# A change to a kernel

A Trainium2 kernel in raw Bass. Each change is traced through the code before it is run; then its result is given, and at the end why.

## The inputs

From the reference program:

~~~python
D_MODEL = 1024
BATCH = 1
SEQ = 512
DEPTH = 2
GRID_W = 64
CTX_LEN = 256
EPS = 1e-6
ADA_SCALE = 0.5
HEAD_DIM = 128
BLOCK = 128
A_Q_HEADS = 8
A_KV_HEADS = 2
A_REP = A_Q_HEADS // A_KV_HEADS
WINDOW = 128
B_Q_HEADS = 8
B_KV_HEADS = 2
B_REP = B_Q_HEADS // B_KV_HEADS
ROPE_THETA = 10000.0
A_Q = A_Q_HEADS * HEAD_DIM
A_KV = A_KV_HEADS * HEAD_DIM
B_Q = B_Q_HEADS * HEAD_DIM
B_KV = B_KV_HEADS * HEAD_DIM
ATTN_SPLITS = [A_Q, A_KV, A_KV, A_Q, B_Q, B_KV, B_KV, B_Q]
ATTN_IN = sum(ATTN_SPLITS)
ATTN_WIDTH = A_Q + B_Q
D_INNER = 2 * D_MODEL
SSM_HEAD_DIM = 64
SSM_HEADS = D_INNER // SSM_HEAD_DIM
SSM_GROUPS = 8
D_STATE = 128
D_CONV = 3
SSM_CHUNK = 128
CONV_DIM = D_INNER + 2 * SSM_GROUPS * D_STATE
SSM_SPLITS = [D_INNER, CONV_DIM, 2 * SSM_HEADS]
SSM_IN = sum(SSM_SPLITS)
kernel_name = "hybrid_ctx_prefix_attn_ssd_backbone"
_drawn_inputs = setup_inputs
def setup_inputs(seed: int = 0) -> dict:
    key = jax.random.key(seed)
    ks = jax.random.split(key, 24)
    na = (DEPTH + 1) // 2
    ns = DEPTH // 2
    nrm = lambda k, shape, scale: jax.random.normal(k, shape, jnp.float32) * scale
    dt0 = jnp.exp(jax.random.uniform(ks[16], (ns, 2, SSM_HEADS), jnp.float32, math.log(1e-3), math.log(1e-1)))
    return {
        "x": nrm(ks[0], (BATCH, SEQ, D_MODEL), 1.0),
        "c": nrm(ks[1], (BATCH, D_MODEL), 1.0),
        "ctx": nrm(ks[2], (BATCH, CTX_LEN, D_MODEL), 1.0),
        "c_ctx": nrm(ks[3], (D_MODEL,), 1.0),
        "w_ada": nrm(ks[4], (DEPTH, D_MODEL, 3 * D_MODEL), ADA_SCALE * D_MODEL ** -0.5),
        "b_ada": nrm(ks[5], (DEPTH, 3 * D_MODEL), 0.01),
        "norm_pre": 1.0 + nrm(ks[6], (DEPTH, D_MODEL), 0.05),
        "norm_post": 1.0 + nrm(ks[7], (DEPTH, D_MODEL), 0.05),
        "attn_w_in": nrm(ks[8], (na, D_MODEL, ATTN_IN), D_MODEL ** -0.5),
        "attn_w_out": nrm(ks[9], (na, ATTN_WIDTH, D_MODEL), ATTN_WIDTH ** -0.5),
        "attn_sink": nrm(ks[10], (na, A_Q_HEADS), 0.5),
        "attn_q_norm": 1.0 + nrm(ks[11], (na, HEAD_DIM), 0.05),
        "attn_k_norm": 1.0 + nrm(ks[12], (na, HEAD_DIM), 0.05),
        "ssm_w_in": nrm(ks[13], (ns, D_MODEL, SSM_IN), D_MODEL ** -0.5),
        "ssm_conv_w": nrm(ks[14], (ns, D_CONV, CONV_DIM), D_CONV ** -0.5),
        "ssm_conv_b": nrm(ks[15], (ns, CONV_DIM), 0.01),
        "ssm_dt_bias": dt0 + jnp.log(-jnp.expm1(-dt0)),
        "ssm_a_log": jnp.log(jax.random.uniform(ks[17], (ns, 2, SSM_HEADS), jnp.float32, 1.0, 16.0)),
        "ssm_d": 1.0 + nrm(ks[18], (ns, SSM_HEADS), 0.1),
        "ssm_norm": 1.0 + nrm(ks[19], (ns, D_INNER), 0.05),
        "ssm_w_out": nrm(ks[20], (ns, D_INNER, D_MODEL), D_INNER ** -0.5),
    }
def setup_inputs(seed=0):
    import zlib
    import numpy as np
    out = dict(_drawn_inputs(seed))
    spreads = {}
    factors = {'b_ada': 2.812,
     'norm_post': 2.793,
     'attn_sink': 8.0,
     'attn_q_norm': 8.0,
     'attn_k_norm': 8.0,
     'ssm_conv_b': 8.0,
     'ssm_d': 4.044,
     'ssm_norm': 4.054}
    for name, (base, spread) in spreads.items():
        noise = np.random.default_rng([zlib.crc32(name.encode()), seed]).standard_normal(out[name].shape)
        drawn = base * np.exp(spread * noise) if base else spread * noise
        out[name] = __import__('jax').numpy.asarray(drawn.astype(out[name].dtype))
    for name, factor in factors.items():
        out[name] = (out[name] * factor).astype(out[name].dtype)
    return out
~~~

## The kernel

This version passes the check below. Parts that the changes do not touch are left out, as marked.

~~~python
import concourse.bass as bass
from concourse import mybir
from contextlib import ExitStack
P = 128
D_MODEL, SEQ, CTX = 1024, 512, 256
TOK = CTX + SEQ
TT = TOK // P
CT = CTX // P
KT = D_MODEL // P
EPS = 1e-6
HEADS = 16
GROUPS = 4
SCALE = P ** -0.5
NR = 4
# ... lines 15 to 17 left out
SSM_GROUPS = 8
SSM_HEADS = 32
GH = SSM_HEADS // SSM_GROUPS
HD = 64
GW = GH * HD
LT = SEQ // P
DIRS = 2
# ... lines 25 to 32 left out
R_LOG, R_EA, R_WE, R_DEC, R_D = 0, 4, 8, 13, 18
TAB_ROWS = 19
STEPS = 5
# ... lines 36 to 38 left out
def build(nc, io):
    f32, f32r = mybir.dt.float32, mybir.dt.float32r
    ALU, ACT, AX = mybir.AluOpType, mybir.ActivationFunctionType, mybir.AxisListType
    PE_, V_, A_, G_ = nc.tensor, nc.vector, nc.scalar, nc.gpsimd
    ds = bass.ds
    keep = ExitStack()
    def sbuf(stack, name, shape, dt=f32):
        return stack.enter_context(nc.sbuf_tensor(name, shape, dt))
    def psum(name, shape):
        return keep.enter_context(nc.psum_tensor(name, shape, f32))
    def sem(name):
        return keep.enter_context(nc.semaphore(name))
    def f(ap):
        return ap.bitcast(f32)
    wraw = sbuf(keep, "wraw", [P, NR, KT, P])
    whi = sbuf(keep, "whi", [P, 2, KT, P], f32r)
# ... lines 55 to 135 left out
    for name, n in (("U", 3 * TOK + SEQ), ("sz", LT * GW), ("E", DIRS * GH * P), ("y1", 2 * GW), ("y2", GW),
                    ("y3", GW), ("yg", GW)):
        places[name] = x1flat[:, at:at + n]
        at += n
    U, sz, E, y1, y2, y3, yg = places.values()
    U = [U[:, i * TOK:min((i + 1) * TOK, 3 * TOK + SEQ)] for i in range(4)]
    with ExitStack() as s:
        rows1 = sbuf(s, "rows1", [P, NROWS - 8])
        TAB = sbuf(s, "TAB", [P, TAB_ROWS, 2 * SSM_HEADS])
        GP = sbuf(s, "GP", [P, TAB_ROWS, DIRS, GH])
        acu = sbuf(s, "acu", [P, TT, 2 * SSM_HEADS])
        ahi = sbuf(s, "ahi", [P, TT, 2 * SSM_HEADS], f32r)
        alo = sbuf(s, "alo", [P, TT, 2 * SSM_HEADS], f32r)
        aghi = sbuf(s, "aghi", [P, LT, DIRS, GH], f32r)
        aglo = sbuf(s, "aglo", [P, LT, DIRS, GH], f32r)
        trir = sbuf(s, "trir", [P, DIRS, P], f32r)
        onesr = sbuf(s, "onesr", [P, P], f32r)
        negr = sbuf(s, "negr", [P, DIRS, P], f32r)
        convh = sbuf(s, "convh", [P, 4 * 32])
        normh = sbuf(s, "normh", [P, 16])
        gtap = sbuf(s, "gtap", [P, 4, 4])
        gnorm = sbuf(s, "gnorm", [P, 2])
        xt = sbuf(s, "xt", [P, TT, GW])
        xthi = sbuf(s, "xthi", [P, LT, GW], f32r)
        xtlo = sbuf(s, "xtlo", [P, LT, GW], f32r)
        bthi = sbuf(s, "bthi", [P, TT, P], f32r)
        btlo = sbuf(s, "btlo", [P, TT, P], f32r)
        bfhi = sbuf(s, "bfhi", [P, 2, SEQ], f32r)
        bflo = sbuf(s, "bflo", [P, 2, SEQ], f32r)
        xw = sbuf(s, "xw", [P, 2, DIRS * GW])
        xwhi = sbuf(s, "xwhi", [P, 2, DIRS * GW], f32r)
        xwlo = sbuf(s, "xwlo", [P, 2, DIRS * GW], f32r)
        hcur = sbuf(s, "hcur", [P, DIRS * GW])
        hdec = sbuf(s, "hdec", [P, DIRS * GW])
        Hhi = sbuf(s, "Hhi", [P, LT, DIRS, GW], f32r)
        Hlo = sbuf(s, "Hlo", [P, LT, DIRS, GW], f32r)
        Wm = sbuf(s, "Wm", [P, GH * P])
# ... lines 173 to 179 stand in the diff
        ynm = sbuf(s, "ynm", [P, GW])
        yvv = sbuf(s, "yvv", [P, 2])
        yrs = sbuf(s, "yrs", [P, 2])
        YT = sbuf(s, "YT", [P, 2, SEQ])
    ph.close()
    ph = ExitStack()
    X2 = sbuf(ph, "X2", [P, TT, D_MODEL])
    with ExitStack() as s:
        Y1hi = sbuf(s, "Y1hi", [P, HEADS, SEQ], f32r)
        Y1lo = sbuf(s, "Y1lo", [P, HEADS, SEQ], f32r)
        Y1raw = sbuf(s, "Y1raw", [P, 2, SEQ])
        Yo1 = sbuf(s, "Yo1", [P, LT, D_MODEL])
        grow1 = sbuf(s, "grow1", [P, D_MODEL])
        junk3 = sbuf(s, "junk3", [P, 512])
        dg1 = sbuf(s, "dg1", [P, KT, P])
    s_small = sem("small_loaded")
    s_x = [sem(f"x_loaded{t}") for t in range(TT)]
    s_w = [sem(f"raw_weights_loaded{i}") for i in range(NR)]
    s_const = sem("constants_made")
    s_whi, s_wlo, s_wused = sem("weight_hi"), sem("weight_lo"), sem("weight_used")
    s_ada = sem("modulation_tile_done")
    s_c = sem("silu_c_step")
    s_mod = sem("modulation_columns")
    s_gain = sem("gain_columns")
    s_ssq, s_var, s_rstd = sem("sum_of_squares"), sem("variance"), sem("rstd")
    s_xn = sem("x_normed")
    s_xt, s_hs, s_hh, s_hl = sem("x_transposed"), sem("h_scaled"), sem("h_hi"), sem("h_lo")
    s_qc, s_ql, s_gc, s_gl = sem("q_ctx_proj"), sem("q_lat_proj"), sem("g_ctx_proj"), sem("g_lat_proj")
    s_rope = sem("rope_step")
    s_qhi, s_qlo = sem("q_hi"), sem("q_lo")
# ... lines 210 to 240 left out
    W_SSM = W_DT + 1
    W_OUT1 = W_SSM + 4 + 6 * SSM_GROUPS - 4
    USES_SSM = [n + 2 * KT // NR for n in USES_OUT0]
    TRI_STEPS = 11
    Q_OUT1 = W_OUT1 - W_SSM
    USES_OUT1 = [n + Q_OUT1 // 3 for n in USES_SSM[:3]] + [USES_SSM[3] + 1]
# ... lines 247 to 263 left out
    s_st, s_hd, s_hc, s_Hh, s_Hl = (sem("state_added"), sem("state_decayed"), sem("state_new"), sem("state_hi"),
                                    sem("state_lo"))
    s_r, s_e, s_ed, s_wm, s_m, s_mh, s_ml = (sem("log_decays"), sem("decays"), sem("decays_dt"), sem("decays_summed"),
                                             sem("cb_decayed"), sem("cb_decayed_hi"), sem("cb_decayed_lo"))
    s_yd, s_y1, s_y2, s_y3, s_yy = sem("y_chunk"), sem("y_off_scaled"), sem("y_diag_d"), sem("y_off_sum"), sem("y_sum")
    s_xD, s_yg, s_yq, s_yv, s_yr, s_yn = (sem("x_d"), sem("y_gated1"), sem("y_squares"), sem("y_variance"),
# ... lines 270 to 280 left out
    ybank = (psS[:, 0:512], psS[:, 512:1024])
# ... lines 282 to 289 left out
    def _(sp):
# ... lines 291 to 293 left out
        for t in range(NR):
            sp.dma_start(wraw[:, t], io["w_ada"][0, t]).then_inc(s_w[t], 16)
        for t in range(TT):
            sp.dma_start(X0[:, t, :], io["xc"][t]).then_inc(s_x[t], 16)
        for t in range(NR, ADA_EARLY):
            sp.wait_ge(s_ada, 2 * (t - NR + 1))
            sp.dma_start(wraw[:, t % NR], io["w_ada"][0, t]).then_inc(s_w[t % NR], 16)
# ... lines 301 to 304 left out
        def w_in_load(u):
            sp.dma_start(wraw[:, u % 2], io["w_in"][u]).then_inc(s_w[u % 2], 16)
        def late_load(n):
            sp.wait_ge(s_ada, 2 * (ADA_EARLY - 2 + n + 1))
            sp.dma_start(wraw[:, 2 + n % 2], io["w_ada_late"][n]).then_inc(s_w[2 + n % 2], 16)
# ... lines 310 to 327 left out
        def head_loads(j):
            for c in range(2):
                sp.wait_ge(s_wlo, W_HEAD0 + 2 * (j - 1) + c + 1)
                sp.dma_start(wraw[:, c], io["w_in"][NW_KV + 2 * j + c]).then_inc(s_w[c], 16)
# ... lines 332 to 336 left out
        for c in (2, 3):
            if c == 2:
                sp.wait_ge(s_ada, 4 * ADA)
            sp.dma_start(wraw[:, c], io["w_out0"][c]).then_inc(s_w[c], 16)
# ... lines 341 to 344 left out
        for c in range(2):
            sp.wait_ge(s_wlo, W_OUT0 - 2 + c + 1)
            sp.dma_start(wraw[:, c], io["w_out0"][c]).then_inc(s_w[c], 16)
# ... lines 348 to 353 left out
        for c in range(NR, 2 * KT):
            sp.wait_ge(s_wlo, W_OUT0 + c - NR + 1)
            sp.dma_start(wraw[:, c % NR], io["w_out0"][c]).then_inc(s_w[c % NR], 16)
        sp.wait_ge(s_wlo, W_OUT0 + 2 * KT)
        sp.dma_start(wraw[:, NR - 1, :, 0:2 * SSM_HEADS], io["w_dt"]).then_inc(s_w[NR - 1], 16)
        def tile_load(q, q3):
            sp.wait_ge(s_wlo, W_SSM + q - 2 if not (isinstance(q, int) and q < 3) else W_OUT0 + 2 * KT - 3 + q)
            sp.dma_start(wraw[:, q3], io["w_ssm"][q]).then_inc(s_w[q3], 16)
# ... lines 362 to 364 left out
        for t in range(LT):
            sp.dma_start(io["x1_spill"][t], X1[:, CT + t, :]).then_inc(s_x1s, 16)
# ... lines 367 to 383 left out
        def out1_load(c):
            if c < NR - 1:
                sp.wait_ge(s_wlo, W_OUT1 - 2 + c)
            elif c == NR - 1:
                sp.wait_ge(s_wlo, W_DT + 1)
            else:
                sp.wait_ge(s_wlo, W_OUT1 + c - NR + 1)
            sp.dma_start(wraw[:, c % NR], io["w_out1"][c]).then_inc(s_w[c % NR], 16)
# ... lines 392 to 403 left out
    def window(b, banded):
        if b < CT:
            lo = hi = 0
        elif banded:
            lo, hi = max(0, b - CT - 1), min(LT, b - CT + 2)
# ... lines 409 to 436 left out
    def _(act):
        def weight_hi(tile, par, slot, use):
            w = 2 * tile + par
            act.wait_ge(s_w[slot], 16 * use)
            free_hi_lo(act, w, par, tile)
            A_.activation(whi[:, par], wraw[:, slot], ACT.Copy).then_inc(s_whi, 1)
# ... lines 443 to 450 left out
        for t in range(TT):
            A_.activation(X0[:, t, :], X0[:, t, :], ACT.Copy, scale=rstd[:, 0, t:t + 1]).then_inc(s_xn, 1)
# ... lines 453 to 474 left out
        def q_hi(e, par):
            act.wait_ge(s_rope, e + 1)
            A_.activation(Qhi[:, par, :], QR[:], ACT.Copy).then_inc(s_qhi, 1)
# ... lines 478 to 486 left out
        for g in range(GROUPS):
# ... lines 488 to 495 left out
            A_.activation(TH[:, 0:CTX], psC[:, 0:CTX], ACT.Copy).then_inc(s_thc, 1)
            act.wait_ge(s_gl, g + 1)
            A_.activation(TH[:, CTX:TOK], psL[1][:, :], ACT.Copy).then_inc(s_thl, 1)
            weight_hi(g + 1, 1, 1, USES_ADA + g + 2)
            act.wait_ge(s_vt, g + 1)
            A_.activation(Vhi[:, :, g * P:(g + 1) * P], psT[:, 0:TOK].rearrange("p (t d) -> p t d", t=TT),
                          ACT.Copy).then_inc(s_vhi, 1)
# ... lines 503 to 506 left out
            A_.activation(Khi[:, g, :], QR[:], ACT.Copy).then_inc(s_qhi, 1)
# ... lines 508 to 514 left out
        def attention(r, last):
            for s in range(SLOTS + 3):
# ... lines 517 to 532 left out
                if 1 <= s <= SLOTS:
# ... lines 534 to 538 left out
                    A_.activation(PThi[:, a // P:TT, (pb % 2) * P:(pb % 2 + 1) * P],
                                  psT[:, a:TOK].rearrange("p (t q) -> p t q", q=P), ACT.Copy).then_inc(s_pth, 1)
# ... lines 541 to 564 left out
        for nh in range(2):
            for c in range(KT):
# ... lines 567 to 569 left out
                if nh == 0:
                    for k in (2 * c, 2 * c + 1):
                        act.wait_ge(s_yld[k % 2], 16 * (k // 2 + 1))
                        A_.activation(Yhi[:, k, :], Yraw[:, k % 2, :], ACT.Copy).then_inc(s_yh, 1)
                        if 1 <= k < HEADS - 1:
                            y_load(k + 1)
                if nh == 0 and c in (5, 7):
                    v = (c - 5) // 2
                    act.wait_ge(s_gr4, KT * (v + 1))
                    A_.activation(grow[:, v, :], psT[:, :], ACT.Copy).then_inc(s_gre, 1)
# ... lines 580 to 591 left out
        for t in range(TT):
            A_.activation(XN[:, t, :], X1[:, t, :], ACT.Copy, scale=rstd[:, 2, t:t + 1]).then_inc(s_xn, 1)
# ... lines 594 to 603 left out
        def ssm_hi(q, q3, q2):
            act.wait_ge(s_w[q3], 16 * (USES_SSM[q3] + 1) + 16 * q)
            A_.activation(whi[:, q2], wraw[:, q3], ACT.Copy).then_inc(s_whi, 1)
        act.wait_ge(s_w[NR - 1], 16 * (USES_SSM[NR - 1] + 1))
        out_chunk_done(act, 2 * KT - 2)
        A_.activation(whi[:, 0, :, 0:H2_], wraw[:, NR - 1, :, 0:H2_], ACT.Copy).then_inc(s_whi, 1)
        out_chunk_done(act, 2 * KT - 1)
        ssm_hi(0, 0, 1)
# ... lines 612 to 618 left out
        A_.activation(ahi[:], dt_a, ACT.Copy).then_inc(s_aa, 1)
# ... lines 620 to 623 left out
        A_.activation(acu[:], cF, ACT.Copy)
        A_.activation(TAB[:, R_EA:R_EA + LT, :], cF[:, CT:TT, :], ACT.Exp)
        for i in range(STEPS):
# ... lines 627 to 647 left out
        ssm_hi(0, 1, 0)
        for i in range(4):
# ... lines 650 to 652 left out
            if i < 2:
                ssm_hi(0 if i == 0 else 1, (2 + i) % 3, (1 + i) % 2)
            elif i == 2:
                ssm_hi(1, 1, 1)
            else:
                ssm_hi(1, 2, 0)
            conv_tanh(0, i, first=i == 0)
        def squares(g, c):
            act.wait_ge(s_yg, LT * g + c + 1)
            A_.activation(y1[:, 0:GW], yg, ACT.Square, accum_out=yss[:, 0:1]).then_inc(s_yq, 1)
        def y_norm(g, c):
            act.wait_ge(s_yr, LT * g + c + 1)
            A_.activation(ynm[:], yg, ACT.Copy, scale=yrs[:, 0:1]).then_inc(s_yn, 1)
        def y_out(g, c):
# ... lines 667 to 670 left out
            for i in range(2):
                last = A_.activation(YT[:, i, c * P:(c + 1) * P], psV[:, i * P:(i + 1) * P], ACT.Copy,
                                     scale=gnorm[:, i:i + 1])
            last.then_inc(s_yte, 1)
        def decays(g, c):
# ... lines 676 to 678 left out
            for d in range(DIRS):
                for h in range(GH):
                    x = slice((d * GH + h) * P, (d * GH + h + 1) * P)
                    last = A_.activation(E[:, x], psT[:, x], ACT.Exp, bias=GP[:, R_LOG + c, d, h:h + 1])
            last.then_inc(s_e, 1)
        def weighted_hi(g, i):
            act.wait_ge(s_xw, STEPS * g + i + 1)
            A_.activation(xwhi[:, i % 2], xw[:, i % 2], ACT.Copy).then_inc(s_xwh, 1)
        def cb_hi(g, c):
            act.wait_ge(s_m, LT * g + c + 1)
            if c:
                act.wait_ge(s_yd, LT * g + c)
            A_.activation(Mhi[:], Mf[:], ACT.Copy).then_inc(s_mh, 1)
        def ssd(g, last):
            G = g + 1
            ps = psT[:, 0:TOK].rearrange("p (t d) -> p t d", t=TT)
            for i in range(3):
                act.wait_ge(s_tx, 3 * g + i + 1)
                A_.activation(xt[:, :, i * P:(i + 1) * P] if i < 2 else bthi[:], ps, ACT.Copy).then_inc(s_txe, 1)
            act.wait_ge(s_txe, 3 * g + 2)
            A_.activation(xthi[:], xt[:, CT:TT, :], ACT.Copy).then_inc(s_txh, 1)
            weighted_hi(g, 0)
            weighted_hi(g, 1)
            act.wait_ge(s_zc, 2 * g + 1)
            if not last:
                ssm_hi(2 * g + 2, 0, 1)
            act.wait_ge(s_u, 4 * g + 4)
            A_.activation(bfhi[:, 0, :], U[2][:, CTX:TOK], ACT.Copy)
            A_.activation(bfhi[:, 1, :], U[3], ACT.Copy).then_inc(s_bfh, 1)
            act.wait_ge(s_zc, 2 * g + 2)
# ... lines 709 to 720 stand in the diff
                    weighted_hi(g, i + 2)
                if i:
# ... lines 723 to 728 stand in the diff
                if i == 2:
                    cb_hi(g, 0)
                if i == 3:
                    decays(g, 1)
                if i == 4 and not last:
                    conv_lat(G, 0)
            if not last:
                conv_ctx(G, 1)
                conv_tanh(G, 0)
                ssm_hi(2 * g + 2, 2, 1)
            for c in range(LT):
                if c < LT - 1:
                    cb_hi(g, c + 1)
                if c < LT - 2:
                    decays(g, c + 2)
                if c == 1 and not last:
                    conv_lat(G, 1)
                    ssm_hi(2 * g + 3, 0, 0)
                if c == 2 and not last:
                    conv_ctx(G, 2)
                    conv_tanh(G, 1)
                if c == 3 and not last:
                    conv_lat(G, 2)
                    ssm_hi(2 * g + 3, 1, 1)
                if c:
                    y_out(g, c - 1)
                squares(g, c)
                y_norm(g, c)
            if not last:
                conv_tanh(G, 2)
                conv_lat(G, 3)
            y_out(g, LT - 1)
            if not last:
                ssm_hi(2 * g + 3, 2, 0)
# ... lines 763 to 774 left out
        for nh in range(2):
            for c in range(KT):
                i = nh * KT + c
                if i >= 2:
                    act.wait_ge(s_w[i % NR], 16 * (USES_OUT1[i % NR] + i // NR + 1))
                    out1_chunk_done(act, i - 2)
                    A_.activation(whi[:, (W_OUT1 + i) % 2], wraw[:, i % NR], ACT.Copy).then_inc(s_whi, 1)
                if nh == 0:
                    for k in (2 * c, 2 * c + 1):
                        act.wait_ge(s_y1ld[k % 2], 16 * (k // 2 + 1))
                        A_.activation(Y1hi[:, k, :], Y1raw[:, k % 2, :], ACT.Copy).then_inc(s_yh, 1)
                        if 1 <= k < HEADS - 1:
                            y1_load(k + 1)
                if nh == 0 and c == 5:
                    act.wait_ge(s_gr1, KT)
                    A_.activation(grow1[:], psT[:, :], ACT.Copy).then_inc(s_gre1, 1)
# ... lines 791 to 797 left out
    def _(dve):
        dve.wait_ge(s_c, 1)
        V_.scalar_tensor_tensor(csilu[:], cth[:], 1.0, csilu[:], ALU.add, ALU.mult).then_inc(s_c, 1)
        def modulation(n, v, slot, tile):
            if n:
                dve.wait_ge(s_ada, n)
            V_.tensor_tensor_reduce(out=product[:], in0=wraw[:, slot].rearrange("p a b -> p (a b)"),
                                    in1=csilu[:, v, :], scale=0.5, scalar=0.0, op0=ALU.mult, op1=ALU.add,
                                    accum_out=mod[:, tile, v:v + 1]).then_inc(s_ada, 1)
        dve.wait_ge(s_c, 2)
        for t in range(ADA_EARLY):
            if t == ADA_EARLY // 2:
                dve.wait_ge(s_ssq, TT)
                V_.tensor_scalar(vvar[:, 0, 0:TT], ssq[:, 0, 0:TT], 1.0 / D_MODEL, EPS, ALU.mult,
                                 ALU.add).then_inc(s_var, 1)
            dve.wait_ge(s_w[t % NR], 16 * (t // NR + 1))
# ... lines 814 to 816 left out
        V_.tensor_tensor(mod[:, 0:ADA_EARLY, :], mod[:, 0:ADA_EARLY, :],
                         bcast2(col("b_ada", 0, ADA_EARLY), ADA_EARLY), ALU.add).then_inc(s_mod, 1)
        dve.wait_ge(s_mod, 1)
        V_.scalar_tensor_tensor(gain[:, 0], mod[:, KT:2 * KT, :], 1.0, bcast2(col("pre", 0, KT), KT),
                                ALU.add, ALU.mult).then_inc(s_gain, 1)
# ... lines 822 to 827 left out
        def rope(e):
# ... lines 829 to 835 left out
            V_.tensor_tensor(x, T1[:], T2[:], ALU.add).then_inc(s_rope, 1)
        def variance(u, factor=1.0):
            dve.wait_ge(s_nq, u + 1)
            V_.tensor_scalar(vq[:], psV[:, 0:TT], factor / P, factor * EPS, ALU.mult,
                             ALU.add).then_inc(s_vq, 1)
        def gate(e, par, part):
            if part == 0:
                dve.wait_ge(s_thc, e + 1)
                V_.scalar_tensor_tensor(SG[:, par, 0:CTX], TH[:, 0:CTX], 1.0, psC[:, 0:CTX], ALU.add,
                                        ALU.mult).then_inc(s_sgc, 1)
            else:
                dve.wait_ge(s_thl, e + 1)
                V_.scalar_tensor_tensor(SG[:, par, CTX:TOK], TH[:, CTX:TOK], 1.0, psL[1][:, :], ALU.add,
# ... lines 849 to 851 left out
        def late_modulation(n0, n1):
            for n in range(n0, n1):
                dve.wait_ge(s_w[2 + n % 2], 16 * (USES_ADA + n // 2 + 1))
# ... lines 855 to 878 left out
        V_.tensor_tensor(mod[:, ADA_EARLY:2 * ADA, :], mod[:, ADA_EARLY:2 * ADA, :],
                         bcast2(col("b_ada", ADA_EARLY, ADA_LATE), ADA_LATE), ALU.add).then_inc(s_adal, 1)
# ... lines 881 to 883 left out
        def attention(r, last):
            for s in range(SLOTS + 3):
# ... lines 886 to 907 left out
                if s < SLOTS:
                    hs, b = s // BLOCKS, s % BLOCKS
                    if hs < 2:
                        dve.wait_ge(s_es, 2 * BLOCKS * r + s + 1)
                        dve.wait_ge(s_ex, n + 1)
                        V_.tensor_tensor(eall[:, p], esum[:, p], esink[:, p], ALU.add).then_inc(s_ea, 1)
# ... lines 914 to 966 left out
        V_.tensor_tensor(ssq[:, 3, 0:TT], ssq[:, 1, 0:TT], ssq[:, 2, 0:TT], ALU.add).then_inc(s_var, 1)
        dve.wait_ge(s_var, 2)
        V_.tensor_scalar(vvar[:, 1, 0:TT], ssq[:, 3, 0:TT], 1.0 / D_MODEL, EPS, ALU.mult, ALU.add).then_inc(s_var, 1)
# ... lines 970 to 972 left out
        for t in range(TT):
            V_.scalar_tensor_tensor(Yo[:, t, :], Yo[:, t, :], rstd[:, 1, t:t + 1], grow[:, int(t < CT), :],
# ... lines 975 to 978 left out
            V_.tensor_tensor(X1[:, t, :], X1[:, t, :], Yo[:, t, :], ALU.add).then_inc(s_res, 1)
        dve.wait_ge(s_ssq, TT + TT)
        V_.tensor_scalar(vvar[:, 2, 0:TT], ssq[:, 0, 0:TT], 1.0 / D_MODEL, EPS, ALU.mult, ALU.add).then_inc(s_var, 1)
        V_.scalar_tensor_tensor(gain[:, 1], mod[:, ADA + KT:ADA + 2 * KT, :], 1.0, bcast2(col("pre", KT, KT), KT),
                                ALU.add, ALU.mult).then_inc(s_gain, 1)
# ... lines 984 to 998 left out
        V_.tensor_tensor(dt_x, psL[0][:, 0:TT * H2_].rearrange("p (t h) -> p t h", t=TT), rows_b(rows1[:, H2_:2 * H2_]),
                         ALU.add).then_inc(s_dt, 1)
# ... lines 1001 to 1003 left out
        V_.tensor_scalar(dt_u, dt_e, 1.0, None, ALU.add).then_inc(s_dt, 1)
        dve.wait_ge(s_dt, 5)
        V_.scalar_tensor_tensor(dt_e, dt_u, -1.0, dt_e, ALU.add, ALU.subtract).then_inc(s_ny, 1)
# ... lines 1007 to 1012 left out
        V_.scalar_tensor_tensor(dt_x, dt_x, 0.0, dt_l, ALU.max, ALU.add).then_inc(s_ny, 1)
# ... lines 1014 to 1016 left out
        V_.tensor_copy(TAB[:, R_D, 0:SSM_HEADS], rows1[:, 2 * H2_:2 * H2_ + SSM_HEADS])
        V_.memset(TAB[:, R_D, SSM_HEADS:H2_], 0.0)
# ... lines 1019 to 1025 left out
        V_.tensor_tensor(TAB[:, R_LOG:R_LOG + LT, :], dt_u[:, CT:TT, :], acu[:, CT:TT, :], ALU.subtract)
        dve.wait_ge(s_cum, 4)
        for i in range(STEPS):
# ... lines 1029 to 1033 left out
        def outer_taps(g, i, u, ps, n, mid, step, done, k):
            dve.wait_ge(mid, k + 1)
            V_.scalar_tensor_tensor(u[:, 1:n], ps[:, 0:n - 1], tap(0, i), u[:, 1:n], ALU.mult, ALU.add).then_inc(step, 1)
            dve.wait_ge(step, k + 1)
            V_.scalar_tensor_tensor(u[:, 0:n - 1], ps[:, 1:n], tap(2, i), u[:, 0:n - 1], ALU.mult,
                                    ALU.add).then_inc(done, 1)
# ... lines 1040 to 1043 left out
        def silu(g, i):
            dve.wait_ge(s_cth, 4 * g + i + 1)
            V_.scalar_tensor_tensor(U[i], CTH[:, 0:SEQ if i == 3 else TOK], 1.0, U[i], ALU.add, ALU.mult).then_inc(s_u, 1)
# ... lines 1047 to 1057 left out
        def variance1(g, c):
            dve.wait_ge(s_yq, LT * g + c + 1)
            V_.tensor_scalar(yvv[:, 0:1], yss[:, 0:1], 0.25 / GW, EPS, ALU.mult, ALU.add).then_inc(s_yv, 1)
        def by_head(ap, n):
            return ap.rearrange("p (h x) -> p h x", x=n)
        def per_head(ap, d0, d1, n):
            return ap.rearrange("p d h -> p (d h)")[:, d0 * GH:d1 * GH].unsqueeze(2).broadcast_to([P, (d1 - d0) * GH, n])
        dve.wait_ge(s_cum, 5)
        def weighted_lo(g, i):
            dve.wait_ge(s_xwh, STEPS * g + i + 1)
            V_.tensor_tensor(xwlo[:, i % 2], xw[:, i % 2], f(xwhi[:, i % 2]), ALU.subtract).then_inc(s_xwl, 1)
        def decay_sum(g, c):
            dve.wait_ge(s_e, LT * g + c + 1)
            V_.tensor_tensor(Wm[:], E[:, 0:GH * P], E[:, GH * P:2 * GH * P], ALU.add).then_inc(s_wm, 1)
        def cb_times(g, c):
            dve.wait_ge(s_wm, LT * g + c + 1)
            dve.wait_ge(s_cb, LT * g + c + 1)
            V_.tensor_tensor(by_head(Mf[:], P), by_head(Wm[:], P),
                             ybank[1][:, 0:P].unsqueeze(1).broadcast_to([P, GH, P]), ALU.mult).then_inc(s_m, 1)
# ... lines 1077 to 1079 left out
        def ssd(g, last):
# ... lines 1081 to 1083 left out
            V_.tensor_copy(GP[:], TAB[:].rearrange("p r (d h) -> p r d h", d=DIRS)[:, :, :, ds(GH * g, GH)]).then_inc(s_gp, 1)
            V_.tensor_copy(aghi[:], f(ahi[:]).rearrange("p t (d h) -> p t d h", d=DIRS)[:, CT:TT, :, ds(GH * g, GH)])
            V_.tensor_copy(aglo[:], f(alo[:]).rearrange("p t (d h) -> p t d h", d=DIRS)[:, CT:TT, :, ds(GH * g, GH)]).then_inc(s_gpa, 1)
            dve.wait_ge(s_txh, g + 1)
            V_.tensor_tensor(xtlo[:], xt[:, CT:TT, :], f(xthi[:]), ALU.subtract).then_inc(s_txl, 1)
# ... lines 1089 to 1096 left out
            V_.scalar_tensor_tensor(sz, thz[:], 1.0, psS[:, :], ALU.add, ALU.mult).then_inc(s_sz, 1)
            dve.wait_ge(s_gp, g + 1)
            for i in range(STEPS):
                if i:
                    dve.wait_ge(s_hc, STEPS * g + i)
                    V_.tensor_tensor(by_head(hdec[:], HD), by_head(hcur[:], HD), per_head(GP[:, R_DEC + i], 0, DIRS, HD),
                                     ALU.mult).then_inc(s_hd, 1)
                    dve.wait_ge(s_hd, (STEPS - 1) * g + i)
                dve.wait_ge(s_st, STEPS * g + i + 1)
                if i == 0:
                    V_.tensor_copy(hcur[:], ybank[0]).then_inc(s_hc, 1)
                else:
                    if i > 1:
                        dve.wait_ge(s_Hl, LT * g + i - 1)
                    V_.tensor_tensor(hcur[:], hdec[:], ybank[0], ALU.add).then_inc(s_hc, 1)
                if i + 2 < STEPS:
                    weighted_lo(g, i + 2)
                if i == 0:
                    decay_sum(g, 0)
                    cb_times(g, 0)
                if i == 2:
                    cb_lo(g, 0)
                if i == 3 and not last:
                    taps_ctx(G, 0)
            if not last:
                taps_lat(G, 0)
                taps_ctx(G, 1)
            dve.wait_ge(s_y1st, 16 * g + 16)
            decay_sum(g, 1)
            V_.tensor_copy(gnorm[:], normh[:, ds(2 * g, 2)]).then_inc(s_gn, 1)
            for c in range(LT):
# ... lines 1128 to 1134 stand in the diff
                if c < LT - 1:
                    cb_times(g, c + 1)
                dve.wait_ge(s_y1, n + 1)
                V_.tensor_tensor(y3, y1[:, 0:GW], y1[:, GW:2 * GW], ALU.add).then_inc(s_y3, 1)
                if c < LT - 1:
                    cb_lo(g, c + 1)
                dve.wait_ge(s_y3, n + 1)
                V_.tensor_tensor(y2, y2, y3, ALU.add).then_inc(s_yy, 1)
                dve.wait_ge(s_yy, n + 1)
                if c:
                    dve.wait_ge(s_yn, n)
                V_.tensor_tensor(yg, y2, sz[:, c * GW:(c + 1) * GW], ALU.mult).then_inc(s_yg, 1)
                if c < LT - 2:
                    decay_sum(g, c + 2)
                variance1(g, c)
                if c == 0 and not last:
                    silu(G, 0)
                if c == 1 and not last:
                    taps_lat(G, 1)
                if c == 2 and not last:
                    silu(G, 1)
                    taps_ctx(G, 2)
            if not last:
                taps_lat(G, 2)
                silu(G, 2)
                taps_lat(G, 3)
                silu(G, 3)
        with dve.Fori(0, SSM_GROUPS - 1) as g:
            ssd(g, False)
        ssd(SSM_GROUPS - 1, True)
# ... lines 1165 to 1175 left out
        V_.tensor_tensor(ssq[:, 3, 0:LT], ssq[:, 1, 0:LT], ssq[:, 2, 0:LT], ALU.add).then_inc(s_var, 1)
        dve.wait_ge(s_var, 5)
        V_.tensor_scalar(vvar[:, 3, 0:LT], ssq[:, 3, 0:LT], 1.0 / D_MODEL, EPS, ALU.mult, ALU.add).then_inc(s_var, 1)
# ... lines 1179 to 1182 left out
        for t in range(LT):
# ... lines 1184 to 1186 left out
            V_.tensor_tensor(X2[:, t, :], X2[:, t, :], Yo1[:, t, :], ALU.add).then_inc(s_res, 1)
    @block.gpsimd
    def _(pool):
        G_.memset(half[:], -0.5).then_inc(s_yst, STORED)
        G_.memset(ones[:], 1.0).then_inc(s_const, 1)
        G_.memset(ident[:], 0.0).then_inc(s_const, 1)
        G_.memset(nothing[:], 0.0).then_inc(s_y1st, 16)
        pool.wait_ge(s_const, 2)
        G_.affine_select(out=ident[:], in_=ident[:], compare_op=ALU.not_equal, fill=1.0, base=0,
                         pattern=[[-1, P]], channel_multiplier=1).then_inc(s_const, 1)
        pool.wait_ge(s_const, 3)
        G_.tensor_copy(identr[:], ident[:]).then_inc(s_const, 1)
        def inv_sqrt(dst, src, n, done):
            G_.tensor_tensor(dst, src, half[:, 0:n], ALU.pow).then_inc(done, 1)
        def weight_lo(w, par, slot):
            pool.wait_ge(s_whi, w + 1)
            G_.tensor_tensor(wlo[:, par], wraw[:, slot], f(whi[:, par]), ALU.subtract).then_inc(s_wlo, 1)
# ... lines 1204 to 1207 left out
        for m in range(2):
            sign = 1 - 2 * m
            G_.memset(T2[:, m * P:(m + 1) * P], 0.0).then_inc(s_mask, 1)
            pool.wait_ge(s_mask, 3 * m + 1)
            G_.affine_select(out=T2[:, m * P:(m + 1) * P], in_=T2[:, m * P:(m + 1) * P], compare_op=ALU.is_ge,
                             fill=MASKED, base=0, pattern=[[sign, P]], channel_multiplier=-sign).then_inc(s_mask, 1)
            pool.wait_ge(s_mask, 3 * m + 2)
            G_.tensor_copy(maskr[:, m, :], T2[:, m * P:(m + 1) * P]).then_inc(s_mask, 1)
        weight_lo(0, 0, 0)
        weight_lo(1, 1, 1)
# ... lines 1218 to 1220 left out
        def q_lo(e, par):
            pool.wait_ge(s_qhi, e + 1)
            G_.tensor_tensor(Qlo[:, par, :], QR[:], f(Qhi[:, par, :]), ALU.subtract).then_inc(s_qlo, 1)
        for g in range(GROUPS):
            weight_lo(2 * g + 2, 0, 0)
            weight_lo(2 * g + 3, 1, 1)
# ... lines 1227 to 1229 left out
        for c in range(2):
            weight_lo(W_HEAD0 + 2 + c, c, c)
        def attention(r, last):
            for s in range(SLOTS + 3):
# ... lines 1234 to 1239 left out
                if not skip(hs := due(s, 4, 5)):
                    weight_lo(W_HEAD0 + 2 * (GROUPS * r + hs + 2), 0, 0)
                if not skip(hs := due(s, 7, 8)):
                    weight_lo(W_HEAD0 + 2 * (GROUPS * r + hs + 2) + 1, 1, 1)
# ... lines 1244 to 1246 left out
        for w in range(W_OUT0 + 2, W_OUT0 + 2 * KT):
            weight_lo(w, w % 2, (w - W_OUT0) % NR)
# ... lines 1249 to 1253 left out
        pool.wait_ge(s_whi, W_DT + 1)
        G_.tensor_tensor(wlo[:, 0, :, 0:H2_], wraw[:, NR - 1, :, 0:H2_], f(whi[:, 0, :, 0:H2_]),
                         ALU.subtract).then_inc(s_wlo, 1)
        weight_lo(W_SSM, 1, 0)
        pool.wait_ge(s_hl, KT + KT)
        G_.tensor_copy(onesr[:], ones[:]).then_inc(s_tri, 1)
        tri = xt[:, 0, 0:P]
        n = 1
        for d in range(DIRS):
            sign = 1 - 2 * d
            for base, fill, dst in ((ones[:], 0.0, trir[:, d, :]), (None, MASKED, negr[:, d, :])):
                if base is None:
                    pool.wait_ge(s_tri, n)
                    G_.memset(tri, 0.0).then_inc(s_tri, 1)
                    n += 1
                    base = tri
                pool.wait_ge(s_tri, n)
                G_.affine_select(out=tri, in_=base, compare_op=ALU.is_ge, fill=fill, base=0, pattern=[[sign, P]],
                                 channel_multiplier=-sign).then_inc(s_tri, 1)
                pool.wait_ge(s_tri, n + 1)
                G_.tensor_copy(dst, tri).then_inc(s_tri, 1)
                n += 2
        for q in range(1, 6):
            weight_lo(W_SSM + q, (W_SSM + q) % 2, q % 3)
        def by_head(ap, n):
            return ap.rearrange("p (h x) -> p h x", x=n)
        def per_head(ap, n):
            return ap.unsqueeze(2).broadcast_to([P, ap.shape[1], n])
        def ssd(g, last):
            w = W_SSM + 6 + 6 * g
            G = g + 1
            pool.wait_ge(s_gp, g + 1)
            pool.wait_ge(s_txe, 3 * g + 2)
            weighted(g, 0)
            weighted(g, 1)
            if not last:
                weight_lo(w, 1, 0)
            else:
# ... lines 1292 to 1313 stand in the diff
                    weight_lo(w + 4, 1, 1)
                pool.wait_ge(s_yv, n + 1)
# ... lines 1316 to 1321 stand in the diff
            for d, u in ((0, FWD[i]), (1, BWD[i])):
                done = G_.tensor_tensor(by_head(xw[:, i % 2, d * GW:(d + 1) * GW], HD), by_head(xt[:, u, :], HD),
                                        per_head(GP[:, R_WE + i, d, :], HD), ALU.mult)
            done.then_inc(s_xw, 1)
        def state_lo(g, i):
            pool.wait_ge(s_Hh, LT * g + i)
            G_.tensor_tensor(Hlo[:, i - 1, 0, :], hcur[:, 0:GW], f(Hhi[:, i - 1, 0, :]), ALU.subtract)
            G_.tensor_tensor(Hlo[:, LT - i, 1, :], hcur[:, GW:2 * GW], f(Hhi[:, LT - i, 1, :]),
                             ALU.subtract).then_inc(s_Hl, 1)
        with pool.Fori(0, SSM_GROUPS - 1) as g:
            ssd(g, False)
        ssd(SSM_GROUPS - 1, True)
        for c in range(2, 2 * KT):
            weight_lo(W_OUT1 + c, (W_OUT1 + c) % 2, c % NR)
        pool.wait_ge(s_var, 6)
        inv_sqrt(rstd[:, 3, 0:LT], vvar[:, 3, 0:LT], LT, s_rstd)
    @block.tensor
    def _(pe):
        def mm3(out, a_hi, a_lo, b_hi, b_lo, start, stop):
            PE_.matmul(out, a_hi, b_hi, start=start, stop=False, skip_group_check=True)
            PE_.matmul(out, a_hi, b_lo, start=False, stop=False, skip_group_check=True)
            return PE_.matmul(out, a_lo, b_hi, start=False, stop=stop, skip_group_check=True)
        pe.wait_ge(s_const, 4)
        pe.wait_ge(s_xn, TT)
        for k in range(KT):
            ps = (psS, psT)[k % 2]
            if k >= 2:
                pe.wait_ge(s_hs, k - 1)
            for t in range(TT):
                last = PE_.transpose(ps[:, t * P:(t + 1) * P], X0[:, t, k * P:(k + 1) * P], ident[:])
            last.then_inc(s_xt, 1)
        def project(e, kind, part, k0, k1, w, done):
# ... lines 1354 to 1356 left out
            for i in range(k0, k1):
# ... lines 1358 to 1360 left out
                a = (whi, whi, wlo)[m][:, par, k, :]
# ... lines 1362 to 1374 left out
        def lat_bank_free(e, kind):
# ... lines 1376 to 1378 left out
            elif isinstance(e, int) and e <= GROUPS:
# ... lines 1380 to 1383 left out
        def tile_ready(w):
            pe.wait_ge(s_whi, w + 1)
# ... lines 1386 to 1425 left out
        def scores(r, s):
# ... lines 1427 to 1435 left out
            if hi > lo:
                keys = slice(CTX + lo * P, CTX + hi * P)
                i = b - CT
# ... lines 1439 to 1455 left out
        def values(r, pair):
# ... lines 1457 to 1463 left out
            todo = [(c, SEQ // P + c, 0, 2) for c in range(CT)]
            if q:
# ... lines 1466 to 1468 left out
                for kt in range(min(lo0, lo1), max(hi0, hi1)):
                    in0, in1 = lo0 <= kt < hi0, lo1 <= kt < hi1
                    if in0 and in1 and slot(kt, lo0, a0) == slot(kt, lo1, a1):
                        todo.append((CT + kt, slot(kt, lo0, a0), 0, 2))
                    else:
                        if in0:
                            todo.append((CT + kt, slot(kt, lo0, a0), 0, 1))
                        if in1:
                            todo.append((CT + kt, slot(kt, lo1, a1), 1, 2))
# ... lines 1478 to 1483 left out
        def next_part(r, s, h, last):
            hs = min(s // BLOCKS, GROUPS - 1)
            if last and hs == GROUPS - 1:
                return
            e, w = GROUPS + GROUPS * r + hs + 1, W_HEAD0 + 2 * (GROUPS * r + hs + 1)
            at = 2 * (s - hs * BLOCKS) + h
            if hs < GROUPS - 1:
                i0, i1 = 8 * at, 8 * at + 8
            else:
                i0, i1 = (6 * at, 6 * at + 6) if at < 12 else (72 + 12 * ((at - 12) // 2), 72 + 12 * ((at - 12) // 2) + 12)
                if at >= 12 and h == 1:
                    return
            kind, part, i0 = i0 // 48, i0 // 24 % 2, i0 % 24
            i1 = i0 + (8 if hs < GROUPS - 1 else 6 if at < 12 else 12)
            if i0 == 0 and part == 0:
                tile_ready(w + kind)
                ctx_bank_free(e, kind)
            if i0 == 0 and part == 1:
                lat_bank_free(e, kind)
            project(e, kind, part, i0, i1, w + kind, ((s_qc, s_gc), (s_ql, s_gl))[part][kind])
        def attention(r, last):
            for s in range(SLOTS + 2):
# ... lines 1506 to 1510 left out
                next_part(r, s, 0, last)
                if 1 <= s <= SLOTS:
                    transposes(r, s - 1)
                next_part(r, s, 1, last)
# ... lines 1515 to 1521 left out
        for nh in range(2):
            for c in range(KT):
                w = W_OUT0 + nh * KT + c
                tile_ready(w)
                for kk in range(2):
                    k = 2 * c + kk
                    wh = whi[:, w % 2, 4 * kk:4 * kk + 4, :].rearrange("p a b -> p (a b)")
# ... lines 1529 to 1565 left out
        for t in range(TT):
            for k in range(KT):
                q = slice(t * P, (t + 1) * P)
                last = mm3(psL[0][:, t * H2_:(t + 1) * H2_], h1hi[:, k, q], h1lo[:, k, q], whi[:, 0, k, 0:H2_],
# ... lines 1570 to 1582 left out
        def project1(g, i, part, k0, k1, q2):
            toks = slice(0, CTX) if part == 0 else slice(CTX, TOK)
            out = psC[:, 0:CTX] if part == 0 else psL[i % 2][:, :]
            for j in range(k0, k1):
                k, m = divmod(j, 3)
                last = PE_.matmul(out, (whi, whi, wlo)[m][:, q2, k, :], (h1hi, h1lo, h1hi)[m][:, k, toks],
# ... lines 1589 to 1591 left out
        def tile_start(g, i, part, w, first):
# ... lines 1593 to 1597 left out
            elif not (first and i < 2):
# ... lines 1599 to 1609 left out
        def ssd(g, last_group):
# ... lines 1611 to 1618 left out
            def z(half, cs):
                for c in cs:
                    q = slice((CT + c) * P, (CT + c + 1) * P)
                    for kk in range(KT // 2):
                        k = half * KT // 2 + kk
                        slot = (1, 0)[half]
                        wh = whi[:, slot, 2 * kk:2 * kk + 2, :].rearrange("p a b -> p (a b)")
                        wl = wlo[:, slot, 2 * kk:2 * kk + 2, :].rearrange("p a b -> p (a b)")
                        last = mm3(psS[:, c * GW:(c + 1) * GW], h1hi[:, k, q], h1lo[:, k, q], wh, wl,
                                   k == 0 and c % 2 == 0, k == KT - 1)
                return last
            def next_part(p):
                if last_group:
                    return
                i, part = ((0, 0), (0, 1), (1, 0), (1, 1), (2, 0), (2, 1), (3, 1))[p // 2]
                if p % 2 == 0:
                    tile_start(G, i, part, W_SSM + 6 + 6 * g + i, False)
                project1(G, i, part, 12 * (p % 2), 12 * (p % 2) + 12, (1, 0, 1, 0)[i])
# ... lines 1637 to 1651 left out
            def cb(c):
                q = slice(c * P, (c + 1) * P)
                mm3(ybank[1][:, 0:P], bfhi[:, 0, q], bflo[:, 0, q], bfhi[:, 1, q], bflo[:, 1, q], True,
# ... lines 1655 to 1665 left out
            pe.wait_ge(s_sz, g + 1)
            pe.wait_ge(s_bfl, g + 1)
            cb(0)
            for i in range(STEPS):
                pe.wait_ge(s_xwl, STEPS * g + i + 1)
                if i:
                    pe.wait_ge(s_hc, STEPS * g + i)
                for d, u in ((0, FWD[i]), (1, BWD[i])):
                    x = slice(d * GW, (d + 1) * GW)
                    last = mm3(ybank[0][:, x], bthi[:, u, :], btlo[:, u, :], xwhi[:, i % 2, x], xwlo[:, i % 2, x],
                               True, True)
                last.then_inc(s_st, 1)
                if i == 2:
                    log_decays(1)
                next_part(i)
            next_part(STEPS)
            pe.wait_ge(s_txl, g + 1)
            for c in range(LT):
                n = LT * g + c
                pe.wait_ge(s_ml, n + 1)
                for h in range(GH):
                    x, m = slice(h * HD, (h + 1) * HD), slice(h * P, (h + 1) * P)
                    last = mm3(ybank[1][:, P + h * HD:P + (h + 1) * HD], Mhi[:, m], Mlo[:, m], xthi[:, c, x],
                               xtlo[:, c, x], True, True)
                last.then_inc(s_yd, 1)
                if c == 0:
                    pe.wait_ge(s_hc, STEPS * (g + 1))
                    pe.wait_ge(s_Hl, LT * (g + 1))
                else:
                    pe.wait_ge(s_y1, n)
# ... lines 1696 to 1707 stand in the diff
            y_transposed(g, LT - 1)
        def y_transposed(g, c):
            pe.wait_ge(s_yn, LT * g + c + 1)
            if c:
                pe.wait_ge(s_yte, LT * g + c)
            for i in range(2):
                last = PE_.transpose(psV[:, i * P:(i + 1) * P], ynm[:, i * P:(i + 1) * P], ident[:])
            last.then_inc(s_yt, 1)
        with pe.Fori(0, SSM_GROUPS - 1) as g:
            ssd(g, False)
        ssd(SSM_GROUPS - 1, True)
        for nh in range(2):
            for c in range(KT):
                i = nh * KT + c
                tile_ready(W_OUT1 + i)
                for kk in range(2):
                    k = 2 * c + kk
                    sl = (W_OUT1 + i) % 2
                    wh = whi[:, sl, 4 * kk:4 * kk + 4, :].rearrange("p a b -> p (a b)")
                    wl = wlo[:, sl, 4 * kk:4 * kk + 4, :].rearrange("p a b -> p (a b)")
                    if nh == 0:
                        pe.wait_ge(s_yl, HEADS + k + 1)
                    for t in range(LT):
                        if k == 0 and nh == 1:
                            pe.wait_ge(s_yo, 2 * TT + t + 1)
                        q = slice(t * P, (t + 1) * P)
                        last = mm3(tok_bank[t], Y1hi[:, k, q], Y1lo[:, k, q], wh, wl, k == 0, k == HEADS - 1)
                        if k == HEADS - 1:
                            last.then_inc(s_half, 1)
                if c < KT - 1:
# ... lines 1738 to 1813 left out
~~~

## The check

Each version is built for the chip and then run in the instruction-level simulator with its race detector on. The run must end, and the outputs must be finite and agree with the reference within bounds. A version can fail by a data race, a semaphore race, a deadlock, NaN or inf, wrong values, a read of memory that it has not written, or a refusal by the build. The simulator fills memory that was never written with NaN and refuses most reads of bytes that still belong to an earlier tile.

## Change 1, to the kernel above

~~~diff
--- before.py
+++ after.py
@@ -173,7 +173,7 @@
         Mf = sbuf(s, "Mf", [P, GH * P])
         Mhi = sbuf(s, "Mhi", [P, GH * P], f32r)
         Mlo = sbuf(s, "Mlo", [P, GH * P], f32r)
-        xD = sbuf(s, "xD", [P, GW])
+        xD = sbuf(s, "xD", [P, 2, GW])
         thz = sbuf(s, "thz", [P, LT * GW])
         CTH = sbuf(s, "CTH", [P, TOK])
         yss = sbuf(s, "yss", [P, 2])
@@ -709,12 +709,6 @@
             A_.activation(thz[:], psS[:, :], ACT.Tanh, scale=0.5).then_inc(s_tz, 1)
             act.wait_ge(s_gp, g + 1)
             decays(g, 0)
-            if not last:
-                ssm_hi(2 * g + 2, 1, 0)
-            else:
-                for c in range(2):
-                    act.wait_ge(s_w[c], 16 * (USES_OUT1[c] + 1))
-                    A_.activation(whi[:, (W_OUT1 + c) % 2], wraw[:, c], ACT.Copy).then_inc(s_whi, 1)
             for i in range(STEPS):
                 if i + 2 < STEPS:
                     act.wait_ge(s_st, STEPS * g + i + 1)
@@ -723,6 +717,12 @@
                     act.wait_ge(s_hc, STEPS * g + i + 1)
                     A_.activation(Hhi[:, i - 1, 0, :], hcur[:, 0:GW], ACT.Copy)
                     A_.activation(Hhi[:, LT - i, 1, :], hcur[:, GW:2 * GW], ACT.Copy).then_inc(s_Hh, 1)
+                if i == 0 and not last:
+                    ssm_hi(2 * g + 2, 1, 0)
+                elif i == 0:
+                    for c in range(2):
+                        act.wait_ge(s_w[c], 16 * (USES_OUT1[c] + 1))
+                        A_.activation(whi[:, (W_OUT1 + c) % 2], wraw[:, c], ACT.Copy).then_inc(s_whi, 1)
                 if i == 2 and not last:
                     act.wait_ge(s_nh, G + 3)
                     conv_ctx(G, 0)
@@ -1128,7 +1128,7 @@
                 n = LT * g + c
                 dve.wait_ge(s_xD, n + 1)
                 dve.wait_ge(s_yd, n + 1)
-                V_.tensor_tensor(y2, ybank[1][:, P:P + GW], xD[:], ALU.add).then_inc(s_y2, 1)
+                V_.tensor_tensor(y2, ybank[1][:, P:P + GW], xD[:, c % 2], ALU.add).then_inc(s_y2, 1)
                 dve.wait_ge(s_yof, n + 1)
                 V_.tensor_tensor(by_head(y1, HD), by_head(ybank[0], HD), per_head(GP[:, R_EA + c], 0, DIRS, HD),
                                  ALU.mult).then_inc(s_y1, 1)
@@ -1292,22 +1292,21 @@
                 weight_lo(W_OUT1, W_OUT1 % 2, 0)
             weighted(g, 2)
             weighted(g, 3)
+            weighted(g, 4)
             if not last:
                 weight_lo(w + 1, 0, 1)
             else:
                 weight_lo(W_OUT1 + 1, (W_OUT1 + 1) % 2, 1)
-            state_lo(g, 1)
-            weighted(g, 4)
-            for i in range(2, STEPS):
+            for i in range(1, STEPS):
                 state_lo(g, i)
             if not last:
                 weight_lo(w + 2, 1, 2)
             for c in range(LT):
                 n = LT * g + c
-                if c:
-                    pool.wait_ge(s_y2, n)
-                G_.tensor_tensor(by_head(xD[:], HD), by_head(xt[:, CT + c, :], HD), per_head(GP[:, R_D, 0, :], HD),
-                                 ALU.mult).then_inc(s_xD, 1)
+                if c == 0:
+                    times_d(g, 0)
+                if c < LT - 1:
+                    times_d(g, c + 1)
                 if c == 1 and not last:
                     weight_lo(w + 3, 0, 0)
                 if c == 3 and not last:
@@ -1316,6 +1315,11 @@
                 inv_sqrt(yrs[:, 0:1], yvv[:, 0:1], 1, s_yr)
             if not last:
                 weight_lo(w + 5, 0, 2)
+        def times_d(g, c):
+            if c >= 2:
+                pool.wait_ge(s_y2, LT * g + c - 1)
+            G_.tensor_tensor(by_head(xD[:, c % 2], HD), by_head(xt[:, CT + c, :], HD), per_head(GP[:, R_D, 0, :], HD),
+                             ALU.mult).then_inc(s_xD, 1)
         def weighted(g, i):
             if i >= 2:
                 pool.wait_ge(s_xwl, STEPS * g + i - 1)
@@ -1696,12 +1700,12 @@
                 q = slice(c * P, (c + 1) * P)
                 mm3(ybank[0], bfhi[:, 1, q], bflo[:, 1, q], Hhi[:, c].rearrange("p d x -> p (d x)"),
                     Hlo[:, c].rearrange("p d x -> p (d x)"), True, True).then_inc(s_yof, 1)
+                next_part(6 + 2 * c)
                 if c < LT - 1:
                     pe.wait_ge(s_y2, n + 1)
                     cb(c + 1)
                 if c < LT - 2:
                     log_decays(c + 2)
-                next_part(6 + 2 * c)
                 if c:
                     y_transposed(g, c - 1)
                 next_part(7 + 2 * c)
~~~

### Trace

1. The hunks in order:
 - SBUF: `xD` grows from `[P, GW]` to `[P, 2, GW]`, 1 KiB more per partition.
 - ACT, before the state loop: `ssm_hi(2 * g + 2, 1, 0)` is removed, and with it the last group's two conversions into `whi` from `wraw[:, 0]` and `wraw[:, 1]`, including their waits on `s_w[c]` and their `s_whi` increments.
 - ACT, in the state loop: the same work returns at `i == 0`, after `weighted_hi(g, 2)`.
 - DVE: the first `y2` add reads `xD[:, c % 2]`.
 - Pool: `weighted(g, 4)` moves ahead of the second `weight_lo`. `state_lo(g, 1)` joins the loop. `xD` is made by `times_d`, one chunk ahead.
 - Pool: `times_d` is defined, waiting on `s_y2` only for `c >= 2`.
 - PE: `next_part(6 + 2 * c)` moves ahead of `wait_ge(s_y2, n + 1)`, `cb(c + 1)` and `log_decays`.

2. `xD` slots. `times_d(g, 0)` and `times_d(g, 1)` both run at c=0 and fill slots 0 and 1. At c=1, `times_d(g, 2)` waits `s_y2 >= 4g + 1`, which is the read of slot 0 by chunk 0. At c=2, `times_d(g, 3)` waits 4g+2, the read of slot 1 by chunk 1. At c=3 none is made. The total is four increments of `s_xD` per group. DVE waits 4g+c+1, so each chunk's slot is full before its read. Does the next group overwrite slot 0 too early? Pool first passes `pool.wait_ge(s_yv, n + 1)` with n=4g+3. That increment is `variance1(g, 3)`, which waits for `s_yq`, which follows `s_yg`, `s_yy` and the y2 add of chunk 3. Both slots have been read. This closes.

3. Operands and names. `by_head(xD[:, c % 2], HD)` views a `[P, 256]` slice as 4 heads by 64, and all operands are SBUF on Pool, so the ban on GpSimd touching PSUM is met. `times_d` stands after `ssd` in the text but before the `Fori` that calls `ssd`, as `weighted` does, so the name resolves.

4. Pool order for groups 0 to 6. Take g=0. Pool runs `weighted` 0 and 1, then `weight_lo(w, 1, 0)`, which waits `s_whi >= w + 1`. ACT raises that in `ssm_hi(2 * g + 2, 0, 1)`, before `bfhi` and before the state loop. Pool goes on to `weighted(g, 2)` (wait `s_xwl >= 1`), `weighted(g, 3)` (2) and `weighted(g, 4)` (3). The last needs DVE's `weighted_lo(g, 2)` at i=0, which needs ACT's `weighted_hi(g, 2)` at i=0, which needs `s_xw >= 3`, already given. Nothing there needs `state_lo`. Then `weight_lo(w + 1, 0, 1)` waits for `ssm_hi(2 * g + 2, 1, 0)`, which ACT now runs right after `weighted_hi(g, 2)`. No cycle in these groups.

5. Does the later `state_lo(g, 1)` block DVE in these groups? DVE at i=2 waits `s_Hl >= 4g + 1` before overwriting `hcur`. Pool reaches `state_lo(g, 1)` after `weight_lo(w + 1)`, and ACT makes `Hhi` for i=1 after `s_hc >= 5g + 2`, which DVE gives at i=1 without an `s_Hl` wait. This closes.

6. Slot 0 of `whi`: the moved conversion still comes after `act.wait_ge(s_zc, 2 * g + 2)`, the end of the z reads. PE first needs tile w+1 in `next_part(4)`, because p // 2 = 2 gives (1, 0). That is at i=4, and it does not precede the states that ACT and Pool need at i=0.

7. The last group, g=7. Pool's lines after `weighted(g, 1)` take the else branch: `weight_lo(W_OUT1, W_OUT1 % 2, 0)`, and only then `weighted(g, 2)`. The `weight_lo` begins `pool.wait_ge(s_whi, w + 1)`, here W_OUT1 + 1. Which ACT instruction gives that value?

8. Count `s_whi`. `W_OUT1 = W_SSM + 4 + 6 * SSM_GROUPS - 4` = W_SSM + 48. Tiles before W_SSM bring the semaphore to W_SSM (the `W_DT` tile is the last of them, as `W_SSM = W_DT + 1`). Before the group loop ACT makes `ssm_hi(0, 0, 1)`, `ssm_hi(0, 1, 0)` and four in `for i in range(4)`: 6. Each of the seven not-last groups makes (0,1), (1,0), (2,1), then (0,0), (1,1), (2,0): 6 each, 42. The total is 48, so `s_whi` is W_SSM + 48 = W_OUT1 on entry to group 7. In group 7 every `ssm_hi` is guarded by `not last`. Pool therefore needs one more increment, and the next one is the c=0 conversion of the moved block.

9. Where is that conversion now? ACT in group 7, i=0, runs `act.wait_ge(s_st, 36)`, then `weighted_hi(g, 2)`, then, under `elif i == 0`, the two conversions. `weighted_hi(g, 2)` begins `act.wait_ge(s_xw, STEPS * g + i + 1)` = 35 + 3 = 38.

10. Value of `s_xw`. Only `weighted` raises it, five times a group: 35 after seven groups, 37 after `weighted(7, 0)` and `weighted(7, 1)`. The 38th increment is `weighted(7, 2)`, which Pool issues after the blocked `weight_lo(W_OUT1, ...)`. Could Pool pass the wait and issue it anyway? The Trainium skill gives the GpSimd queue and the ScalarE queue as strict FIFO, so a later instruction in the stream does not overtake the stuck one.

11. The cycle: Pool waits for `s_whi >= W_OUT1 + 1`, given by ACT after `s_xw >= 38`, given by Pool after that same `s_whi` wait. In the old order ACT made both conversions ahead of the state loop, waiting only on the `w_out1` loads and not on `s_xw`. For c=0 that load waits `s_wlo >= W_OUT1 - 2`, reachable from earlier tiles, so no outside event is missing and none breaks the ring. PE is not held up before this: state 0 needs `s_xwl >= 36`, which comes from `weighted(7, 0)`. It then stalls at i=2 for `s_xwl >= 38`, and DVE stalls in `weighted_lo(7, 2)`.

12. The PE move. `next_part(6)` is (1, 1) on tile w+1, already converted. `next_part(8)` opens tile w+2, whose hi comes from ACT before its chunk loop and whose lo comes from Pool before its own. `next_part(10)` needs a latent bank whose taps for tile 0 DVE runs before its chunk loop. At c=3 there is no `cb`, so the move only puts `next_part(12)` where it was. The body of `tile_start` is left out, but its printed producers precede the moved calls. In the last group `next_part` returns at once.

13. Ranking. The `xD` double buffer, the state reordering in groups 0 to 6 and the PE reorder show no fault. The ring in group 7 holds on every schedule, because it follows from two in-order queues and exact semaphore counts. The forecast is that the run completes groups 0 to 6 and then stops in the last, peeled group, with Pool at `s_whi` and ACT at `s_xw`.

Verdict before the run: it deadlocks (chance of passing: 2 in 100).

### Result

The version deadlocked.

~~~text
DeadlockException: Deadlock detected!
simulate(): machine quiescent with 22 timeline(s) still parked — deadlock:
  core 0 I-1784: parked on SemWait { wait: SyncWait { sync_type: semaphore, id: 208, ant_name: Some("x_weighted"), wait_mode: sem_ge_imm, wait_value: Some(38), wait_reg: None }, receive_overhead_ns: 8 }
  core 0 I-3717: parked on SemWait { wait: SyncWait { sync_type: semaphore, id: 209, ant_name: Some("x_weighted_hi"), wait_mode: sem_ge_imm, wait_value: Some(38), wait_reg: None }, receive_overhead_ns: 7 }
  core 0 I-4248: parked on SemWait { wait: SyncWait { sync_type: semaphore, id: 112, ant_name: Some("weight_hi"), wait_mode: sem_ge_imm, wait_value: Some(106), wait_reg: None }, receive_overhead_ns: 35 }
[cut]
~~~

## Trying a fix

Steps 9 to 11 found this ring. In the cut message, I-1784 is ACT's `x_weighted` wait for 38, `weight_hi` 106 is likely Pool's W_OUT1 + 1, and I-3717 is DVE's `x_weighted_hi` wait. Pool must issue `weighted(7, 2)` first; moving its `weight_lo` keeps ACT's new order.

~~~diff
--- before.py
+++ after.py
@@ -1289,6 +1289,4 @@
             if not last:
                 weight_lo(w, 1, 0)
-            else:
-                weight_lo(W_OUT1, W_OUT1 % 2, 0)
             weighted(g, 2)
             weighted(g, 3)
@@ -1297,4 +1295,5 @@
                 weight_lo(w + 1, 0, 1)
             else:
+                weight_lo(W_OUT1, W_OUT1 % 2, 0)
                 weight_lo(W_OUT1 + 1, (W_OUT1 + 1) % 2, 1)
             for i in range(1, STEPS):
~~~

In group 7 Pool now raises `s_xw` to 40 without needing a new `s_whi`, so ACT passes 38 and converts both tiles; the two `weight_lo` calls keep their order and count. The lows that the loads for c=0 and c=1 need are finished in group 6. The main risk is a fault in the last chunks or the output phase that the stop hid, or a left-out `s_wlo` dependence; neither looks likely. Chance of passing: 88 in 100.

The patched version passed the check.

The check passed with the ring gone; the patched version was not run on a chip. The patch cures the fault and keeps every part of the change. It gives up only the last group's early `weight_lo(W_OUT1, ...)`, which now follows `weighted(g, 4)`. "Pool must issue `weighted(7, 2)` first" is too strong: ACT could instead convert c=0 before `weighted_hi(g, 2)`. No run tested the `xD` or PE hunk alone. The lines where SP calls `out1_load` are left out, so that the loads for c=0 and c=1 need nothing from group 7 rests on the waits printed in `out1_load` and on that unseen order; the pass agrees with it.

## Why change 1 failed

The rule comes from the code: no wait may depend on an increment that sits behind it in a ring of in-order streams. Before the change, ACT converted both tiles ahead of the state loop, and that block waited only on their loads. ACT's earlier waits on `s_xw` went no higher than 37, which Pool gives before `weight_lo(W_OUT1, ...)`. A chip would hang too: the cycle is in semaphore counts and strict FIFO queues. No chip run is shown.

The trace in hindsight. The forecast was right, and by the real cause. Steps 7 to 11 decided it, and they hold. Step 12 rested partly on the left-out body of `tile_start`, as it says. The patched version keeps the two-slot `xD`, the `state_lo` reordering and the `next_part` move, so its pass supports steps 2, 4, 5 and 12 together. The trace named no second fault, and the patched run showed none.

To carry over. When a producer moves behind another wait on its engine, trace every consumer branch, the peeled last iteration separately, and check that the consumer's stream does not hold that wait's increment, directly or through another engine, behind its own wait on the moved producer.
